# Final output phase: reordered row tiles scaled at evacuation, and a last residual step split into two feature tiles

A Trainium2 kernel in raw Bass, reviewed for correctness before it was run.

## The reference

~~~python
import jax, jax.numpy as jnp
from jax import lax
import numpy as np
D_MODEL = 2048
BATCH = 1
SEQ = 256
DEPTH = 2
DEC_BATCH = 8
DEC_SEQ = 8
PAST_LEN = 2048
PAGE_SIZE = 128
N_MIXERS = 2
N_DELTA_LAYERS = (DEPTH + 1) // N_MIXERS
N_POOL_LAYERS = DEPTH // N_MIXERS
EXPAND = 2
D_INNER = EXPAND * D_MODEL
HEAD_DIM = 128
N_QK_HEADS = D_MODEL // HEAD_DIM
N_V_HEADS = D_INNER // HEAD_DIM
QK_DIM = N_QK_HEADS * HEAD_DIM
CONV_WIDTH = 4
CONV_DIM = 2 * QK_DIM + D_INNER
DELTA_IN_DIM = CONV_DIM + D_INNER + 2 * N_V_HEADS
CHUNK = 64
POOL_WINDOWS = (2, 4, 8, 16)
N_POOL_GROUPS = len(POOL_WINDOWS)
POOL_GROUP_DIM = D_INNER // N_POOL_GROUPS
POOL_BUF = max(POOL_WINDOWS) - 1
NORM_EPS = 1e-6
kernel_name = 'hybrid_gated_delta_pool_decoder_step'
def rmsnorm(x, w):
    xf = x.astype(jnp.float32)
    y = xf * lax.rsqrt(jnp.mean(xf * xf, axis=-1, keepdims=True) + NORM_EPS)
    return (y * w.astype(jnp.float32)).astype(x.dtype)
def l2norm(x):
    return x * lax.rsqrt(jnp.sum(x * x, axis=-1, keepdims=True) + NORM_EPS)
def causal_conv(x, buf, w):
    t = x.shape[1]
    xp = jnp.concatenate([buf.astype(x.dtype), x], axis=1)
    y = w[0] * xp[:, 0:t]
    for j in range(1, CONV_WIDTH):
        y = y + w[j] * xp[:, j:j + t]
    return jax.nn.silu(y), xp[:, -(CONV_WIDTH - 1):].astype(buf.dtype)
def _to_chunks(a, n, c):
    b, t = a.shape[:2]
    a = jnp.pad(a, [(0, 0), (0, n * c - t)] + [(0, 0)] * (a.ndim - 2))
    a = a.reshape((b, n, c) + a.shape[2:])
    return jnp.transpose(a, (1, 0, 3, 2) + tuple(range(4, a.ndim)))
def gated_delta_rule(q, k, v, g, beta, s0):
    b, t, h, _ = q.shape
    dv = v.shape[-1]
    c = min(CHUNK, t)
    n = -(-t // c)
    q, k, v = _to_chunks(q, n, c), _to_chunks(k, n, c), _to_chunks(v, n, c)
    g, beta = _to_chunks(g, n, c), _to_chunks(beta, n, c)
    gc = jnp.cumsum(g, axis=-1)
    diff = gc[..., :, None] - gc[..., None, :]
    incl = jnp.tril(jnp.ones((c, c), dtype=bool))
    strict = jnp.tril(jnp.ones((c, c), dtype=bool), -1)
    decay_incl = jnp.exp(jnp.where(incl, diff, -jnp.inf))
    decay_strict = jnp.where(strict, decay_incl, 0.0)
    kb = k * beta[..., None]
    lmat = jnp.einsum('nbhcd,nbhed->nbhce', kb, k) * decay_strict
    eye = jnp.eye(c, dtype=jnp.float32)
    tmat = lax.linalg.triangular_solve(lmat + eye, jnp.broadcast_to(eye, lmat.shape),
                                       left_side=True, lower=True, unit_diagonal=True)
    u_base = jnp.einsum('nbhce,nbhef->nbhcf', tmat, v * beta[..., None])
    w_dec = jnp.einsum('nbhce,nbhed->nbhcd', tmat, kb * jnp.exp(gc)[..., None])
    qk = jnp.einsum('nbhcd,nbhed->nbhce', q, k) * decay_incl
    qg = q * jnp.exp(gc)[..., None]
    g_last = gc[..., -1]
    kdec = k * jnp.exp(g_last[..., None] - gc)[..., None]
    def step(s, xs):
        u_b, w_c, qg_c, qk_c, kd_c, gl = xs
        u = u_b - jnp.einsum('bhcd,bhde->bhce', w_c, s)
        o = jnp.einsum('bhcd,bhde->bhce', qg_c, s) + jnp.einsum('bhce,bhef->bhcf', qk_c, u)
        s = s * jnp.exp(gl)[..., None, None] + jnp.einsum('bhcd,bhce->bhde', kd_c, u)
        return s, o
    s_final, o = lax.scan(step, s0, (u_base, w_dec, qg, qk, kdec, g_last))
    o = jnp.transpose(o, (1, 0, 3, 2, 4)).reshape(b, n * c, h, dv)[:, :t]
    return o, s_final
def delta_mixer(h, s0, conv_buf, w_in, conv_w, a_log, dt_bias, o_norm_w, w_out):
    b, t, _ = h.shape
    proj = h @ w_in
    qkv, z, beta_raw, a_raw = jnp.split(
        proj, [CONV_DIM, CONV_DIM + D_INNER, CONV_DIM + D_INNER + N_V_HEADS], axis=-1)
    qkv, conv_new = causal_conv(qkv, conv_buf, conv_w)
    q, k, v = jnp.split(qkv.astype(jnp.float32), [QK_DIM, 2 * QK_DIM], axis=-1)
    rep = N_V_HEADS // N_QK_HEADS
    q = jnp.repeat(l2norm(q.reshape(b, t, N_QK_HEADS, HEAD_DIM)) * (HEAD_DIM ** -0.5), rep, axis=2)
    k = jnp.repeat(l2norm(k.reshape(b, t, N_QK_HEADS, HEAD_DIM)), rep, axis=2)
    v = v.reshape(b, t, N_V_HEADS, HEAD_DIM)
    beta = jax.nn.sigmoid(beta_raw.astype(jnp.float32))
    g = -jnp.exp(a_log.astype(jnp.float32)) * jax.nn.softplus(
        a_raw.astype(jnp.float32) + dt_bias.astype(jnp.float32))
    o, s_new = gated_delta_rule(q, k, v, g, beta, s0.astype(jnp.float32))
    o = rmsnorm(o, o_norm_w) * jax.nn.silu(z.astype(jnp.float32).reshape(b, t, N_V_HEADS, HEAD_DIM))
    out = o.reshape(b, t, D_INNER).astype(h.dtype) @ w_out
    return out, s_new.astype(s0.dtype), conv_new
def pool_mixer(h, buf, start_pos, w_in, w_group, scale, w_out):
    b, t, _ = h.shape
    proj = h @ w_in
    u, z = jnp.split(proj, [D_INNER], axis=-1)
    xp = jnp.concatenate([buf.astype(u.dtype), u], axis=1).astype(jnp.float32)
    cs = jnp.pad(jnp.cumsum(xp, axis=1), ((0, 0), (1, 0), (0, 0)))
    end = cs[:, POOL_BUF + 1:POOL_BUF + 1 + t]
    pos = start_pos + jnp.arange(t, dtype=jnp.int32)
    means = []
    for gi, win in enumerate(POOL_WINDOWS):
        sl = slice(gi * POOL_GROUP_DIM, (gi + 1) * POOL_GROUP_DIM)
        start = cs[:, POOL_BUF + 1 - win:POOL_BUF + 1 - win + t, sl]
        cnt = jnp.minimum(pos + 1, win).astype(jnp.float32)[None, :, None]
        means.append((end[..., sl] - start) / cnt)
    pooled = jnp.concatenate(means, axis=-1) - xp[:, POOL_BUF:]
    mixed = jnp.einsum('btgc,gcd->btgd', pooled.reshape(b, t, N_POOL_GROUPS, POOL_GROUP_DIM),
                       w_group.astype(jnp.float32)).reshape(b, t, D_INNER)
    y = mixed * scale.astype(jnp.float32) * jax.nn.silu(z.astype(jnp.float32))
    out = y.astype(h.dtype) @ w_out
    return out, xp[:, -POOL_BUF:].astype(buf.dtype)
def setup_inputs(seed: int = 0) -> dict:
    key = jax.random.key(seed)
    ks = jax.random.split(key, 20)
    f32 = jnp.float32
    nd, npl = N_DELTA_LAYERS, N_POOL_LAYERS
    dt = jnp.exp(jax.random.uniform(ks[7], (nd, N_V_HEADS), f32, np.log(1e-3), np.log(1e-1)))
    return {
        'x_prompt': jax.random.normal(ks[0], (BATCH, SEQ, D_MODEL), f32),
        'x_sample': jax.random.normal(ks[1], (DEC_BATCH, DEC_SEQ, D_MODEL), f32),
        'state_delta': 0.1 * jax.random.normal(ks[2], (nd, DEC_BATCH, N_V_HEADS, HEAD_DIM, HEAD_DIM), f32),
        'cache_conv': jax.random.normal(ks[3], (nd, DEC_BATCH, CONV_WIDTH - 1, CONV_DIM), f32),
        'cache_pool': jax.random.normal(ks[4], (npl, DEC_BATCH, POOL_BUF, D_INNER), f32),
        'norm_w': 1.0 + 0.02 * jax.random.normal(ks[5], (DEPTH, D_MODEL), f32),
        'final_norm_w': 1.0 + 0.02 * jax.random.normal(ks[6], (D_MODEL,), f32),
        'delta_w_in': jax.random.normal(ks[8], (nd, D_MODEL, DELTA_IN_DIM), f32) * D_MODEL ** -0.5,
        'delta_conv_w': jax.random.normal(ks[9], (nd, CONV_WIDTH, CONV_DIM), f32) * CONV_WIDTH ** -0.5,
        'delta_a_log': jnp.log(jax.random.uniform(ks[10], (nd, N_V_HEADS), f32, 1.0, 16.0)),
        'delta_dt_bias': dt + jnp.log(-jnp.expm1(-dt)),
        'delta_o_norm_w': 1.0 + 0.02 * jax.random.normal(ks[11], (nd, HEAD_DIM), f32),
        'delta_w_out': jax.random.normal(ks[12], (nd, D_INNER, D_MODEL), f32) * D_INNER ** -0.5,
        'pool_w_in': jax.random.normal(ks[13], (npl, D_MODEL, 2 * D_INNER), f32) * D_MODEL ** -0.5,
        'pool_w_group': jax.random.normal(ks[14], (npl, N_POOL_GROUPS, POOL_GROUP_DIM, POOL_GROUP_DIM), f32) * POOL_GROUP_DIM ** -0.5,
        'pool_scale': 1.0 + 0.02 * jax.random.normal(ks[15], (npl, D_INNER), f32),
        'pool_w_out': jax.random.normal(ks[16], (npl, D_INNER, D_MODEL), f32) * D_INNER ** -0.5,
    }
def reference(x_prompt, x_sample, state_delta, cache_conv, cache_pool, norm_w, final_norm_w,
              delta_w_in, delta_conv_w, delta_a_log, delta_dt_bias, delta_o_norm_w, delta_w_out,
              pool_w_in, pool_w_group, pool_scale, pool_w_out):
    bp = x_prompt.shape[0]
    s_zero = jnp.zeros((bp,) + state_delta.shape[2:], state_delta.dtype)
    c_zero = jnp.zeros((bp,) + cache_conv.shape[2:], cache_conv.dtype)
    p_zero = jnp.zeros((bp,) + cache_pool.shape[2:], cache_pool.dtype)
    hp, hs = x_prompt, x_sample
    sd_p, cc_p, cp_p, sd_s, cc_s, cp_s = [], [], [], [], [], []
    for i in range(DEPTH):
        j = i // N_MIXERS
        np_in, ns_in = rmsnorm(hp, norm_w[i]), rmsnorm(hs, norm_w[i])
        if i % N_MIXERS == 0:
            ws = (delta_w_in[j], delta_conv_w[j], delta_a_log[j], delta_dt_bias[j],
                  delta_o_norm_w[j], delta_w_out[j])
            op, sp, cp = delta_mixer(np_in, s_zero, c_zero, *ws)
            os_, ss, cs = delta_mixer(ns_in, state_delta[j], cache_conv[j], *ws)
            sd_p.append(sp); cc_p.append(cp); sd_s.append(ss); cc_s.append(cs)
        else:
            ws = (pool_w_in[j], pool_w_group[j], pool_scale[j], pool_w_out[j])
            op, pp = pool_mixer(np_in, p_zero, 0, *ws)
            os_, ps = pool_mixer(ns_in, cache_pool[j], PAST_LEN, *ws)
            cp_p.append(pp); cp_s.append(ps)
        hp = hp + op
        hs = hs + os_
    y_prompt = rmsnorm(hp, final_norm_w)
    y_sample = rmsnorm(hs, final_norm_w)
    new_state_delta_p = jnp.stack(sd_p)
    new_cache_conv_p = jnp.stack(cc_p)
    new_cache_pool_p = jnp.stack(cp_p)
    new_state_delta_s = jnp.stack(sd_s)
    new_cache_conv_s = jnp.stack(cc_s)
    new_cache_pool_s = jnp.stack(cp_s)
    return (y_prompt, y_sample, new_state_delta_p, new_cache_conv_p, new_cache_pool_p,
            new_state_delta_s, new_cache_conv_s, new_cache_pool_s)
_drawn_inputs = setup_inputs
def setup_inputs(seed=0):
    import zlib
    import numpy as np
    out = dict(_drawn_inputs(seed))
    spreads = {}
    factors = {'final_norm_w': 2.789, 'delta_o_norm_w': 4.822, 'pool_scale': 6.801}
    for name, (base, spread) in spreads.items():
        noise = np.random.default_rng([zlib.crc32(name.encode()), seed]).standard_normal(out[name].shape)
        drawn = base * np.exp(spread * noise) if base else spread * noise
        out[name] = __import__('jax').numpy.asarray(drawn.astype(out[name].dtype))
    for name, factor in factors.items():
        out[name] = (out[name] * factor).astype(out[name].dtype)
    return out
~~~

## The kernel before

This version passed the check below.

Parts that the change does not touch are left out, as marked.

~~~python
import concourse.bass as bass
from concourse import mybir
P = 128
NPT, NSEQ, SLEN = 256, 8, 8
T = NPT + NSEQ * SLEN
DM, DI = 2048, 4096
KT = DM // P
NH = DM // P
QKV = 2 * DM + DI
TAPS = 4
SW = SLEN + TAPS - 1
S_AT = NPT + TAPS - 1
CW = S_AT + NSEQ * SW
CV = CW - (TAPS - 1)
WINDOWS = (2, 4, 8, 16)
NG = len(WINDOWS)
PB = max(WINDOWS) - 1
PSW = SLEN + PB
PS_AT = PB + NPT
PW = PS_AT + NSEQ * PSW
EPS = 1e-6
NEG = -1e30
TILE_LEVELS = 5
BL = 32
S_LEVELS = 3
PK = 4
LEAD = 2
F32, F32R, U8 = mybir.dt.float32, mybir.dt.float32r, mybir.dt.uint8
ALU = mybir.AluOpType
ACT = mybir.ActivationFunctionType
HEADS = 4
OUT_A = HEADS + 12 * NH
POOL = OUT_A + 64
OUT_B = POOL + 40 * NG
EARLY = 6
J_POOL = 16
J_OUT_B = J_POOL + 12 * NG
V_SCALE, V_O = 3 * KT, 5 * KT
GC, NBETA, HBETA, NBE, EGC, DEC = (5 * k for k in range(6))
EGL = 30
def build(nc, x_prompt, x_sample, state_delta, cache_conv, cache_pool, norm_w, final_norm_w, delta_w_in,
# ... lines 42 to 165 left out
    ps = nc.alloc_psum_tensor("ps", [P, 8, 512], F32)
    D0, D1, D2, D3 = (ps[:, n, :] for n in (4, 5, 6, 7))
    ht_dram = nc.dram_tensor("ht_save", (P, KT * T), F32, kind="Internal").ap()
    gc_dram = nc.dram_tensor("gc_rows", (NH * 5, P), F32, kind="Internal").ap()
    sems = {}
    def E(name):
        if name not in sems:
            sems[name] = nc.alloc_semaphore(name)
# ... lines 174 to 178 left out
    ENG = ("pe", "act", "dve", "pool")
# ... lines 180 to 221 left out
    def split_lo(dve, n, slot, width=1024):
        dve.wait_ge(E("w_hi"), n + 1)
        nc.vector.tensor_tensor(wlo[:, slot, 0:width], wraw[:, slot, 0:width], whi[:, slot, 0:width].bitcast(F32),
                                ALU.subtract).then_inc(E("w_lo"), 1)
    def k_tile(slot, k_w, hi, lo, k_x, pair, first, last, halves=(0, 1)):
        mm = nc.tensor.matmul
        for h in halves:
# ... lines 229 to 234 left out
    X_BANKS = (4, 5, 6, 7, 1)
    BY_ACT = (0, 2, 4, 6) + tuple(range(8, KT))
    BY_DVE = (1, 3, 5, 7)
    def tile_bank(k):
        return ps[:, X_BANKS[k % 5], :]
    def tile_kept(eng, k):
        if k in BY_ACT:
            eng.wait_ge(E("act_tiles"), BY_ACT.index(k) + 1)
        else:
            eng.wait_ge(E("dve_tiles"), BY_DVE.index(k) + 1)
    sq_tok = convout[:].rearrange("p n c -> p (n c)")
    def delta_sp(sp):
        def two_blocks(slot, k0, c1, c2):
            dst = wraw[:, slot, :].rearrange("p (k c) -> p k c", k=PK)
            return ((dst[:, :, 0:P], w_in[:, k0:k0 + PK, bass.ds(c1, P)]),
# ... lines 250 to 266 left out
        def cache_rows(i):
            cc = cache_conv[0].rearrange("b r c -> (b r) c")
            for q, c0 in enumerate((i * P, i * P + DM, i * 256 + 2 * DM, i * 256 + (2 * DM + P))):
                sp.dma_start(cc_in[32 * q:32 * q + 24, :], cc[:, bass.ds(c0, P)]).then_inc(E("cc_landed"), 16)
        def head_piece(i, n, j):
            load(sp, n + j, j % 4, two_blocks(j, PK * j, i * P, i * P + DM) if j < 4 else
# ... lines 273 to 291 left out
        def cache_store(i):
            sp.wait_ge(E("cc_out"), i + 1)
            s_rows, p_rows = new_cc_s[0].rearrange("b r c -> (b r) c"), new_cc_p[0, 0]
            for q, c0 in enumerate((i * P, i * P + DM, i * 256 + 2 * DM, i * 256 + (2 * DM + P))):
                sp.dma_start(s_rows[:, bass.ds(c0, P)], cc_out[32 * q:32 * q + 24, :]).then_inc(E("cc_dma"), 16)
                sp.dma_start(p_rows[:, bass.ds(c0, P)], cc_out[32 * q + 24:32 * q + 27, :]).then_inc(E("cc_dma"), 16)
        for j in range(8):
            head_piece(0, HEADS, j)
# ... lines 300 to 358 left out
    def delta_pool(pool):
# ... lines 360 to 370 left out
        NB = P // SLEN
# ... lines 372 to 468 left out
    def delta_act(act):
        sc = nc.scalar
        def tile(k):
            act.wait_ge(E("tiles_t"), k + 1)
            sc.activation(ht[:, k, :], tile_bank(k)[:, 0:T], ACT.Copy).then_inc(E("act_tiles"), 1)
        act.wait_ge(E("consts"), 8)
        sc.activation(small[:, 63:64], ones[:, 0:1], ACT.Sqrt)
        for m, rows in enumerate((P, P, 64)):
            act.wait_ge(E(f"x_in{m}"), 16)
            sc.activation(sq_x[0:rows, DM * m:DM * m + DM], xtok[0:rows, m, :], ACT.Square,
                          accum_out=small[0:rows, 3 + m:4 + m]).then_inc(E("sumsq"), 1)
        tile(0)
        act.wait_ge(E("ms"), 1)
# ... lines 482 to 488 left out
        for k in range(KT):
# ... lines 490 to 494 left out
            if k == 8:
                act.wait_ge(E("act_tiles"), 12)
                act.wait_ge(E("dve_tiles"), 4)
                act.dma_start(ht_dram, ht[:].rearrange("p k t -> p (k t)")).then_inc(E("ht_saved"), 16)
            act.wait_ge(E("xnorm"), k + 1)
            sc.activation(xhi[:, k, :], sq[:, k % 4, :], ACT.Copy).then_inc(E("x_hi"), 1)
        split_hi(act, HEADS, 0)
# ... lines 502 to 506 left out
        act.wait_ge(E("g_in"), 3)
        sc.activation(gt[:], graw[:, :, 0:32], ACT.Tanh, scale=0.5).then_inc(E("g_act"), 1)
        act.wait_ge(E("g_in"), 4)
        sc.activation(ge[:], gy[:], ACT.Abs).then_inc(E("g_act"), 1)
        act.wait_ge(E("g_act"), 3)
        sc.activation(ge[:], ge[:], ACT.Exp, scale=-1.0).then_inc(E("g_act"), 1)
        act.wait_ge(E("g_act"), 4)
        sc.activation(ge[:], ge[:], ACT.Ln, bias=1.0).then_inc(E("g_act"), 1)
# ... lines 515 to 523 left out
        def qk_evac(i, used):
            act.wait_ge(E("w_used"), used)
            if loop_of(i):
                act.wait_ge(E("conv"), i * 16)
# ... lines 528 to 530 left out
        def v_evac(i, used):
            act.wait_ge(E("w_used"), used)
            if loop_of(i):
                act.wait_ge(E("conv"), i * 16)
# ... lines 535 to 537 left out
        def z_evac(i, used):
            act.wait_ge(E("z_half"), i + 1)
            if loop_of(i):
                act.wait_ge(E("gate"), i)
            sc.activation(zraw[:, 0, :], ps[:, 0, 0:T], ACT.Copy)
            act.wait_ge(E("w_used"), used)
            sc.activation(zraw[:, 1, :], ps[:, 1, 0:T], ACT.Copy).then_inc(E("z_evac"), 1)
        def cc_evac(i, bank):
            if loop_of(i):
                act.wait_ge(E("conv"), i * 16)
# ... lines 548 to 573 left out
        def silus(i):
            if loop_of(i):
                act.wait_ge(E("ksqs1"), i)
            act.wait_ge(E("conv"), i * 16 + 16)
            sc.activation(silu[:, 0:2, :], convout[:, 0:2, :], ACT.Tanh, scale=0.5).then_inc(E("tanh"), 1)
            sc.activation(silu[:, 2:4, :], convout[:, 2:4, :], ACT.Tanh, scale=0.5).then_inc(E("tanh"), 1)
            z_evac(i, i * 12 + (HEADS + 12))
            act.wait_ge(E("silu"), i + 1)
# ... lines 582 to 588 left out
        def delta(n, split, cached, store, next_silus, quarter, v_next, tail_next):
# ... lines 590 to 610 left out
            act.wait_ge(E("z_evac"), n)
            sc.activation(gate[:], zraw[:], ACT.Tanh, scale=0.5).then_inc(E("z_tanh"), 1)
            if quarter:
                split(1)
# ... lines 615 to 622 left out
            split(3)
            def diagonal(rows):
                act.wait_ge(E("y4"), n)
                for h in rows:
# ... lines 627 to 710 left out
        def out_split(j):
            split_hi(act, OUT_A + LEAD + j, (LEAD + j) % 4)
        act.wait_ge(E("w_used"), OUT_A)
        branch_hi(0)
        delta(NH, out_split, lambda: None, lambda: None, lambda: None, branch_hi, lambda: None, lambda: None)
    def delta_dve(dve):
        v = nc.vector
        def tile(k):
            dve.wait_ge(E("tiles_t"), k + 1)
            v.tensor_copy(ht[:, k, :], tile_bank(k)[:, 0:T]).then_inc(E("dve_tiles"), 1)
        tile(1)
        dve.wait_ge(E("sumsq"), 3)
        v.tensor_scalar(small[:, 0:2], small[:, 3:5], 1.0 / DM, EPS, ALU.mult, ALU.add)
        v.tensor_scalar(small[0:64, 2:3], small[0:64, 5:6], 1.0 / DM, EPS, ALU.mult, ALU.add).then_inc(E("ms"), 1)
        dve.wait_ge(E("rms"), 1)
        v.reciprocal(small[:, 9:11], small[:, 6:8])
# ... lines 727 to 736 left out
        v.tensor_copy(vecs[:, 0:V_SCALE], ps[:, 0, 320:320 + V_SCALE])
        v.tensor_scalar(vecs[:, V_SCALE:V_O + 1], ps[:, 0, 320 + V_SCALE:321 + V_O], 0.5, None, ALU.mult).then_inc(E("vecs"), 1)
        v.tensor_copy(rb[:], ps[:, 0, 0:T]).then_inc(E("rb"), 1)
        dve.wait_ge(E("rb"), 1)
        dve.wait_ge(E("vecs"), 1)
        def conv_table():
            cw = ps[:, 2, 0:256].rearrange("p (t n) -> p t n", t=TAPS)
            for q in range(2):
                v.tensor_copy(convw[:, :, q, :].rearrange("p h t -> p t h"), cw[:, :, NH * q:NH * q + NH])
            for q in range(2):
                last = v.tensor_copy(convw[:, :, 2 + q, :].rearrange("p h t -> p t h"),
                                     cw[:, :, 2 * NH:4 * NH].rearrange("p t (h v) -> p t h v", v=2)[:, :, :, q])
            last.then_inc(E("vecs"), 1)
        def low_x(k):
            dve.wait_ge(E("x_hi"), k + 1)
            v.tensor_tensor(xlo[:, k, :], sq[:, k % 4, :], xhi[:, k, :].bitcast(F32), ALU.subtract
                            ).then_inc(E("x_lo"), 1)
        for k in range(KT):
# ... lines 755 to 757 left out
            v.scalar_tensor_tensor(sq[:, k % 4, :], ht[:, k, :], vecs[:, k:k + 1], rb[:], ALU.mult, ALU.mult
                                   ).then_inc(E("xnorm"), 1)
            if k in (1, 3, 7, 11):
                n = (k + 1) // 4
# ... lines 762 to 765 left out
        split_lo(dve, HEADS, 0)
        dve.wait_ge(E("w_used"), 4)
        v.tensor_copy(gfeat[:], ps[:, 3, 0:T]).then_inc(E("g_in"), 1)
        split_lo(dve, HEADS + 1, 1)
# ... lines 770 to 818 left out
        dve.wait_ge(E("g_vec"), 7)
        v.tensor_scalar(blocks(gct[:], NH), table[:, :, GC:GC + 5], -1.0, None, ALU.mult).then_inc(E("g_vec"), 1)
        split_lo(dve, HEADS + 6, 2)
        dve.wait_ge(E("g_pe"), 4)
# ... lines 823 to 863 left out
        def delta(n, d, split, conv_next, weights_next, decays_next, silus_next, quarter):
# ... lines 865 to 874 left out
            dve.wait_ge(E("squares"), n * 2 - 1)
            v.tensor_scalar(small[:, 3:6], small[:, 57:60], 4 * EPS, None, ALU.add).then_inc(E("sums"), 1)
            v.tensor_copy(k_tok[:], blocks(D1[:, 0:384], 3)).then_inc(E("k_tok"), 1)
            if quarter:
# ... lines 879 to 884 left out
            for half in range(2):
                v.tensor_tensor(scaled[:, :, 2 * half:2 * half + 2], betas[:, :, 2 * half:2 * half + 2],
                                small[:, 21:23].rearrange("p (o c) -> p o c", o=1).to_broadcast([P, 2, 2]), ALU.mult)
            v.tensor_scalar(scaled[:, :, 4], betas[:, :, 4], small[:, 23:24], None, ALU.mult).then_inc(E("nb"), 1)
            dve.wait_ge(E("qkv_ps"), n * 3 - 1)
            dve.wait_ge(E("hb"), n)
# ... lines 891 to 924 left out
            for k in range(1, TILE_LEVELS + 1):
# ... lines 926 to 943 left out
                if k == 4:
                    dve.wait_ge(E("rqe"), n)
                    v.tensor_scalar(o_m[:, 4, :], D3[:, 384:512], small[:, 20:21], None, ALU.mult).then_inc(E("o4"), 1)
                if k < TILE_LEVELS:
                    dve.wait_ge(E("c_all"), 1)
# ... lines 949 to 1013 left out
            v.scalar_tensor_tensor(b[:, :, NPT:T], blocks(D1[:, 0:P], 2), vecs[:, V_O:V_O + 1], gate[:, :, NPT:T],
                                   ALU.mult, ALU.mult).then_inc(E("dve_round"), 1)
        for j in range(8, 10):
            split_lo(dve, HEADS + j, j % 4)
# ... lines 1018 to 1025 left out
        decay_exponents(0)
        v.tensor_copy(small[:, 62:63], ones[:, 0:1]).then_inc(E("dve_round"), 1)
        with dve.Fori(1, NH) as i:
            delta(i, i - 1, lambda j, i=i: split_lo(dve, i * 12 + (HEADS + LEAD + j), (LEAD + j) % 4),
                  lambda half, j, i=i: conv(i, half, j), lambda i=i: conv_weights(i), lambda i=i: decay_exponents(i),
                  lambda i=i: silus(i), None)
        def early_job(j):
            dve.wait_ge(E("w_used"), OUT_A + 4 * j + 4)
            dve.wait_ge(E("ht_in"), 16)
            tiles = ht[:, 2 * j:2 * j + 2, :]
# ... lines 1036 to 1046 left out
    def delta_pe(pe):
# ... lines 1048 to 1058 left out
        def gates_tile(k):
# ... lines 1060 to 1066 left out
            if k % 4 == 3:
                last.then_inc(E("w_used"), 1)
        for k in range(KT):
            if k >= 5:
# ... lines 1071 to 1088 left out
        pe.wait_ge(E("rb"), 1)
        def project(i, at, count):
            for p in range(at, at + count):
                job, k = p // KT, p % KT
# ... lines 1093 to 1104 left out
                elif k == KT - 1:
                    for h in range(2):
                        for kk in (KT - 2, KT - 1):
                            last = k_tile(slot, kk % PK, xhi, xlo, kk, job % 2, False, kk == KT - 1, (h,))
                        if h == 0:
                            last.then_inc(E("z_half"), 1)
                if k % PK == PK - 1:
                    last.then_inc(E("w_used"), 1)
        def cache_in(i, bank):
            tr(bank[:, 384:512], cc_in[:], ident[:]).then_inc(E("cc_t"), 1)
        def cache_out(i):
            pe.wait_ge(E("tail"), i + 1)
# ... lines 1117 to 1129 left out
        cache_in(0, D0)
        pe.wait_ge(E("vecs"), 2)
        project(0, 16, 4)
        pe.wait_ge(E("g_vec"), 3)
# ... lines 1134 to 1149 left out
        def delta(n, fill, first, cached_landed, cached_in, cached_out, cached_gone):
# ... lines 1151 to 1178 left out
            G = [(slice(h, h + BL), h) for h in range(0, P, BL)]
# ... lines 1180 to 1286 left out
            fill(None)
        def beside(i):
            at = [0]
            def fill(count):
                count = 48 - at[0] if count is None else count
                project(i, at[0], count)
# ... lines 1293 to 1301 left out
                pe.wait_ge(E("cc_evac"), i + 1)
                cache_out(i)
            def cached_gone(i=i):
                pe.wait_ge(E("cc_out"), i + 1)
            delta(i, fill, 4, cached_landed, cached_in, cached_out, cached_gone)
        def beside_last():
            at = [0]
            def fill(count):
                count = 48 - at[0] if count is None else count
                for p in range(at[0], at[0] + count):
                    job, k = p // KT, p % KT
                    if k == 0:
                        pe.wait_ge(E(f"free{job % 2}"), job // 2 + 1)
                        if job == 1:
                            pe.wait_ge(E("squares"), NH * 2)
                    if k % PK == 0:
                        pe.wait_ge(E("w_lo"), OUT_A + p // PK + 1)
                        pe.wait_ge(E("b_lo"), k // PK + 1)
                    last = k_tile((p // PK) % 4, k % PK, xhi, xlo, k, job % 2, k == 0, k == KT - 1)
                    if k % PK == PK - 1:
                        last.then_inc(E("w_used"), 1)
                at[0] += count
            return fill
        delta(NH, beside_last(), 0, lambda: None, lambda: None, lambda: None, lambda: None)
    def norm_root(act, r):
        act.wait_ge(E("ms"), r + 1)
        nc.scalar.activation(rb2[:], rb2[:], ACT.Sqrt).then_inc(E("rms"), 1)
    def norm_scale(dve, r):
        dve.wait_ge(E("ssum"), r)
        nc.vector.tensor_scalar(rb2[:], D0[:, 0:T], 1.0 / DM, EPS, ALU.mult, ALU.add).then_inc(E("ms"), 1)
        dve.wait_ge(E("rms"), r + 1)
        nc.vector.reciprocal(rb2[:], rb2[:]).then_inc(E("rinv"), 1)
        dve.wait_ge(E("rinv"), r + 1)
    def out_sp(sp, r, first, w3):
        for half in range(2):
            with sp.Fori((4, 0)[half] if r == 1 else 1 - half, 8) as j:
                for pc in range(4):
                    load(sp, j * 4 + (first + 32 * half + pc), pc, one_block(pc, w3, KT * half + PK * pc, j * 256))
        if r == 1:
            for pc in range(4):
                load(sp, first + 64 + pc, pc, one_block(pc, pw_in, PK * pc, 0))
        else:
            act0, dve0 = len(BY_ACT), len(BY_DVE)
            for name, count, g, c0, c1 in (("dve_tiles", dve0 + 5, 1, 0, 1024), ("act_tiles", act0 + 4, 0, 0, 1536),
                                           ("dve_tiles", dve0 + 7, 1, 1024, DM), ("act_tiles", act0 + 5, 0, 1536, DM),
                                           ("dve_tiles", dve0 + 8, 2, 0, 1024), ("act_tiles", act0 + 7, 2, 1024, DM)):
                sp.wait_ge(E(name), count)
                y = y_prompt[0, P * g:P * g + P, :] if g < 2 else y_sample.rearrange("b s c -> (b s) c")
                sp.dma_start(y[:, c0:c1], ytok[0:64 if g == 2 else P, g, c0:c1]).then_inc(E("rows_out"), 16)
            sp.wait_ge(E("rows_out"), 6 * 16)
            sp.wait_ge(E("cc_dma"), 128 * NH)
            sp.wait_ge(E("delta_out"), 48 * NH + 16)
            sp.wait_ge(E("cp_dma"), 32 * NH + 16)
    def out_pool(pool, r):
        for j in range(1, 7):
            pool.wait_ge(E("sqp"), 8 * (r - 1) + j + 1)
            if j > 1:
                pool.wait_ge(E("sq_sum"), 6 * (r - 1) + j - 1)
            nc.gpsimd.tensor_tensor(sacc[:], sacc[:], sqp[:, j % 2, :, :], ALU.add).then_inc(E("sq_sum"), 1)
    Y_BANKS = (5, 6, 7, 2, 3)
    def y_rows(n):
        s, g = n // 3, n % 3
        rows = 64 if g == 2 else P
        return ytok[0:rows, g, 512 * s:512 * s + 512], ps[0:rows, Y_BANKS[n % 5], :]
    def y_scale(g):
        return small[0:64 if g == 2 else P, 9 + g:10 + g]
    def out_act(act, r, first, job0):
        sc = nc.scalar
        def splits(n, count):
            for pc in range(count):
                split_hi(act, n + (first + LEAD + pc), (LEAD + pc) % 4)
        def branch_hi(ch):
            sc.activation(bhi[:, 4 * ch:4 * ch + 4, :], branch[:, KT + 4 * ch:KT + 4 * ch + 4, :], ACT.Copy
                          ).then_inc(E("b_hi"), 1)
        def square(j):
            act.wait_ge(E(f"free{j % 2}"), (job0 + 8) // 2 + j // 2 + 2)
            if j >= 3:
                act.wait_ge(E("sq_sum"), 6 * (r - 1) + j - 2)
            elif r == 2:
                act.wait_ge(E("ssum"), 1)
                act.wait_ge(E("cp_dma"), 32 * NH + 16)
            to = sqp[:, j % 2, :, :] if j else sacc[:]
            sc.activation(to, ht[:, 2 * j:2 * j + 2, :], ACT.Square).then_inc(E("sqp"), 1)
        def weighted(j):
            act.wait_ge(E("sqp"), 8 + j + 1)
            for k in range(2 * j, 2 * j + 2):
                sc.activation(ht[:, k, :], ht[:, k, :], ACT.Copy, scale=vecs[:, 2 * KT + k:2 * KT + k + 1]
                              ).then_inc(E("xnorm"), 1)
        def y_tile(n, scale=1.0):
            act.wait_ge(E("tiles_t"), KT + n + 1)
            to, bank = y_rows(n)
            sc.activation(to, bank, ACT.Copy, scale=scale).then_inc(E("act_tiles"), 1)
        def next_x(j):
            for k in range(2 * j, 2 * j + 2):
                sc.activation(xhi[:, k, :], ht[:, k, :], ACT.Copy, scale=vecs[:, KT + k:KT + k + 1]).then_inc(E("x_hi"), 1)
        if r == 1:
            splits(12, 4)
        else:
            with act.Fori(0, 4) as j:
                splits(j * 4, 4)
        for j in range(4, 8):
            splits(4 * j, 4)
            if j == 4 and r == 1:
                for e in ("pe", "dve", "pool"):
                    act.wait_ge(E(f"{e}_round"), NH + 1)
                act.wait_ge(E("delta_out"), 48 * NH + 16)
            if j == 4 and r == 2:
                for pair in range(2):
                    act.wait_ge(E(f"free{pair}"), job0 // 2 + 1)
            branch_hi(j - 4)
        for j in range(8):
            splits(32 + 4 * j, 2 if r == 2 and j == 7 else 4)
            if r == 2 and j == 7:
                sc.activation(small[:, 63:64], ones[:, 0:1], ACT.Sqrt)
                y_tile(0)
            square(j)
            if r == 1:
                next_x(j)
            else:
                weighted(j)
        if r == 2:
            y_tile(4)
            act.wait_ge(E("ms"), 3)
            sc.activation(small[:, 6:9], small[:, 0:3], ACT.Sqrt).then_inc(E("rms"), 1)
            y_tile(6)
            act.wait_ge(E("rinv"), 3)
            act.wait_ge(E("act_tiles"), len(BY_ACT) + 3)
            sc.activation(ytok[:, 0, 0:1536], ytok[:, 0, 0:1536], ACT.Copy, scale=y_scale(0)).then_inc(E("act_tiles"), 1)
            y_tile(9, y_scale(0))
            y_tile(8, y_scale(2))
            y_tile(11, y_scale(2))
    def out_dve(dve, r, first, job0):
        v = nc.vector
        def splits(n, count):
            for pc in range(count):
                split_lo(dve, n + (first + LEAD + pc), (LEAD + pc) % 4)
        def branch_lo(ch):
            dve.wait_ge(E("b_hi"), 8 * (r - 1) + 4 + ch + 1)
            v.tensor_tensor(blo[:, 4 * ch:4 * ch + 4, :], branch[:, KT + 4 * ch:KT + 4 * ch + 4, :],
                            bhi[:, 4 * ch:4 * ch + 4, :].bitcast(F32), ALU.subtract).then_inc(E("b_lo"), 1)
        def residual(half, j):
            if half == 1:
                dve.wait_ge(E(f"free{j % 2}"), job0 // 2 + j // 2 + 2)
            dve.wait_ge(E("w_used"), first + 32 * half + 4 * j + 4)
            dve.wait_ge(E("ht_in"), 32)
            tiles = ht[:, 2 * j:2 * j + 2, :]
            v.tensor_tensor(tiles, ps[:, 2 * (j % 2):2 * (j % 2) + 2, 0:T], tiles, ALU.add).then_inc(E(f"free{j % 2}"), 1)
        def next_x(j):
            for k in range(2 * j, 2 * j + 2):
                dve.wait_ge(E("x_hi"), KT + k + 1)
                v.scalar_tensor_tensor(xlo[:, k, :], ht[:, k, :], vecs[:, KT + k:KT + k + 1], xhi[:, k, :].bitcast(F32),
                                       ALU.mult, ALU.subtract).then_inc(E("x_lo"), 1)
        for j in range(3 if r == 1 else 0, 8):
            splits(4 * j, 4)
            if j >= 4:
                branch_lo(j - 4)
            residual(0, j)
        for j in range(8):
            splits(32 + 4 * j, 2 if r == 2 and j == 7 else 4)
            if r == 1 and j > 0:
                next_x(j - 1)
            residual(1, j)
        if r == 1:
            next_x(7)
        if r == 2:
            def y_tile(n, scale=1.0):
                dve.wait_ge(E("tiles_t"), KT + n + 1)
                to, bank = y_rows(n)
                v.tensor_scalar(to, bank, scale, None, ALU.mult).then_inc(E("dve_tiles"), 1)
            def y_part(g):
                rows = ytok[0:64 if g == 2 else P, g, 0:1024]
                v.tensor_scalar(rows, rows, y_scale(g), None, ALU.mult).then_inc(E("dve_tiles"), 1)
            for n in (1, 2, 3):
                y_tile(n)
            dve.wait_ge(E("ssum"), 2)
            v.tensor_scalar(small[:, 0:2], ps[:, 0:2, 0], 1.0 / DM, EPS, ALU.mult, ALU.add)
            v.tensor_scalar(small[0:64, 2:3], D0[0:64, 0:1], 1.0 / DM, EPS, ALU.mult, ALU.add).then_inc(E("ms"), 1)
            y_tile(5)
            dve.wait_ge(E("rms"), 3)
            v.reciprocal(small[:, 9:12], small[:, 6:9]).then_inc(E("rinv"), 1)
            dve.wait_ge(E("rinv"), 3)
            dve.wait_ge(E("dve_tiles"), len(BY_DVE) + 4)
            dve.wait_ge(E("act_tiles"), len(BY_ACT) + 2)
            y_part(1)
            y_tile(7, y_scale(1))
            y_tile(10, y_scale(1))
            y_part(2)
    def out_pe(pe, r, first, job0):
        mm = nc.tensor.matmul
        Y_FREE = {5: ("act_tiles", 1), 6: ("dve_tiles", 1), 7: ("dve_tiles", 2), 8: ("dve_tiles", 3),
                  9: ("act_tiles", 2), 10: ("dve_tiles", 4), 11: ("act_tiles", 3)}
        def turn(n):
            s, g = n // 3, n % 3
            pe.wait_ge(E("xnorm"), KT + 4 * s + 4)
            if n == 3:
                pe.wait_ge(E("free1"), job0 // 2 + 9)
            if n in Y_FREE:
                name, count = Y_FREE[n]
                pe.wait_ge(E(name), count + (len(BY_ACT) if name == "act_tiles" else len(BY_DVE)))
            rows = 64 if g == 2 else P
            b = ps[0:rows, Y_BANKS[n % 5], :]
            for q in range(4):
                last = nc.tensor.transpose(b[:, P * q:P * q + P], ht[:, 4 * s + q, P * g:P * g + rows], ident[:])
            last.then_inc(E("tiles_t"), 1)
        def job(j, jb, half, beside=None):
            hi, lo = ((xhi, xlo), (bhi, blo))[half]
            for pc in range(4):
                pe.wait_ge(E("w_lo"), j * 4 + (first + 32 * half + pc + 1))
                pe.wait_ge(E("b_lo"), 8 * (r - 1) + 4 * half + pc + 1)
                for k in range(4):
                    last = k_tile(pc, k, hi, lo, 4 * pc + k, jb, pc + k == 0, pc + k == 6)
                last.then_inc(E("w_used"), 1)
                if pc == 2 and beside:
                    beside()
        sum_groups = ((P, 0, 0), (P, 1, 1), (64, 2, 4))
        def early_sums():
            pe.wait_ge(E("sq_sum"), 12)
            for n, m, bank in sum_groups:
                for q in range(2):
                    mm(ps[0:n, bank, 0:1], sacc[:, q, P * m:P * m + n], ones[:, 0:1], start=q == 0, stop=False)
        for half in range(2):
            if half == 0 and r == 1:
                pe.wait_ge(E("free1"), job0 // 2 + 2)
                job(3, 1, half)
            with pe.Fori(2 if half == 0 and r == 1 else 0, 4 if half == 0 else 3) as i:
                for jb in range(2):
                    pe.wait_ge(E(f"free{jb}"), i + (job0 // 2 + 4 * half + 1))
                    job(i * 2 + jb, jb, half)
        pe.wait_ge(E("free0"), job0 // 2 + 4 + 4)
        job(6, 0, 1)
        pe.wait_ge(E("free1"), job0 // 2 + 4 + 4)
        job(7, 1, 1, early_sums if r == 2 else None)
        if r == 2:
            for n in range(6):
                turn(n)
            pe.wait_ge(E("sqp"), 16)
            for n, m, bank in sum_groups:
                for q in range(2):
                    last = mm(ps[0:n, bank, 0:1], sqp[:, 1, q, P * m:P * m + n], ones[:, 0:1], start=False, stop=q == 1)
            last.then_inc(E("ssum"), 1)
            for n in range(6, 12):
                turn(n)
            return
        pe.wait_ge(E("sq_sum"), 6 * r)
        mm(D0[:, 0:T], ones[:], sacc[:, 0, :], start=True, stop=False)
        mm(D0[:, 0:T], ones[:], sacc[:, 1, :], start=False, stop=False)
    def last_squares(pe, r):
        pe.wait_ge(E("sqp"), 8 * r)
        nc.tensor.matmul(D0[:, 0:T], ones[:], sqp[:, 1, 0, :], start=False, stop=False)
        nc.tensor.matmul(D0[:, 0:T], ones[:], sqp[:, 1, 1, :], start=False, stop=True).then_inc(E("ssum"), 1)
    def z_cols(gi, t):
        return t * 256 + (1024 * gi + DI)
    def mix_sp(sp):
        sp.dma_start(new_cp_s[0, :, 0:PB - SLEN, :], cache_pool[0, :, SLEN:PB, :]).then_inc(E("cp_dma"), 16)
        cp = cache_pool[0].rearrange("b r c -> (b r) c")
        for gi in range(NG):
            base = POOL + 40 * gi
            wg = pool_w_group[0, gi].rearrange("(k p) c -> p k c", p=P)
            def cached_and_z(t):
                sp.wait_ge(E("cp_t"), t + (4 * gi + 1))
                sp.dma_start(cp_in[0:NSEQ * PB, :], cp[:, bass.ds(t * 256 + 1024 * gi, 256)]).then_inc(E("cp_landed"), 16)
                for pc in range(4):
                    load(sp, t * 8 + (base + 4 + pc), pc, one_block(pc, pw_in, PK * pc, z_cols(gi, t)))
            with sp.Fori(0, 3) as t:
                cached_and_z(t)
                for pc in range(4):
                    load(sp, t * 8 + (base + 8 + pc), pc, one_block(pc, pw_in, PK * pc, t * 256 + (1024 * gi + 256)))
            cached_and_z(3)
            for q in range(8):
                load(sp, base + 32 + q, q % 4, one_block(q % 4, wg, PK * (q % 2), 256 * (q // 2)))
            for pc in range(4):
                c1 = 1024 * (gi + 1) if gi + 1 < NG else 0
                load(sp, base + 40 + pc, pc, one_block(pc, pw_in if gi + 1 < NG else pw_out, PK * pc, c1))
    def mix_pool(pool):
        gp = nc.gpsimd
        pool.wait_ge(E("w_used"), POOL)
        gp.memset(ubuf[:, :, 0:PB], 0.0).then_inc(E("mix_consts"), 1)
        for gi, win in enumerate(WINDOWS):
            for t in range(PB):
                gp.memset(rcount[:, gi, t:t + 1], 1.0 / min(t + 1, win))
        gp.memset(rcount[:, :, PB:PB + 1], 1.0).then_inc(E("mix_consts"), 1)
    def mix_act(act):
        sc = nc.scalar
        for c, name in enumerate(("ptail", "cp_out")):
            sc.activation(small[:, 8 + c:9 + c], ones[:, 0:1], ACT.Copy).then_inc(E(name), 1)
        def tile(gi, t):
# ... lines 1588 to 1605 left out
            act.wait_ge(E("pooled"), t + (g4 + 2))
            act.wait_ge(E("w_used"), base)
            sc.activation(phi[:, bass.ds(t * 2, 2), :], pooled[:], ACT.Copy).then_inc(E("p_hi"), 1)
            act.wait_ge(E("cp_o"), t + (g4 + 2))
# ... lines 1610 to 1617 left out
            act.wait_ge(E("zs"), t + (g4 + 1))
            sc.activation(ztanh[:], s2z[:, bass.ds(t * 2, 2), :], ACT.Tanh, scale=0.5).then_inc(E("ztanh"), 1)
        for gi in range(NG):
            base = POOL + 40 * gi
# ... lines 1622 to 1625 left out
            for q in range(8):
                split_hi(act, base + 32 + LEAD + q, (LEAD + q) % 4)
                if gi == NG - 1 and q % 2 == 1:
                    ch = q // 2
                    act.wait_ge(E("w_used"), base + 32)
                    sc.activation(xhi[:, 4 * ch:4 * ch + 4, :], branch[:, 4 * ch:4 * ch + 4, :], ACT.Copy).then_inc(E("b_hi"), 1)
    def mix_dve(dve):
# ... lines 1633 to 1635 left out
        def tile(gi, t):
# ... lines 1637 to 1643 left out
            if gi == 0 and isinstance(t, int):
                norm_scale(dve, 1)
            dve.wait_ge(E("w_used"), t * 8 + (base + 4))
            dve.wait_ge(E("ptail"), t + (g4 + 1))
            v.tensor_tensor(ubuf[:, :, PB:PS_AT], ps[:, 0:2, 0:NPT],
# ... lines 1649 to 1687 left out
            s2 = s2z[:, bass.ds(t * 2, 2), :]
            dve.wait_ge(E("w_used"), t * 8 + (base + 8))
            v.tensor_tensor(s2, ps[:, 2:4, 0:T], rb2[:].rearrange("p (o c) -> p o c", o=1).to_broadcast([P, 2, T]), ALU.mult
                            ).then_inc(E("zs"), 1)
            dve.wait_ge(E("zs"), t + (g4 + 1))
            v.tensor_copy(small[:, 0:1], ones[:, 0:1]).then_inc(E("free1"), 1)
            dve.wait_ge(E("ztanh"), t + (g4 + 1))
            v.scalar_tensor_tensor(s2, ztanh[:], 1.0, s2, ALU.add, ALU.mult).then_inc(E("s2z"), 1)
        for gi in range(NG):
# ... lines 1697 to 1701 left out
            for jb in range(4):
                for q in (2 * jb, 2 * jb + 1):
                    split_lo(dve, base + 32 + LEAD + q, (LEAD + q) % 4)
                if gi == NG - 1:
                    dve.wait_ge(E("b_hi"), 8 + jb + 1)
                    v.tensor_tensor(xlo[:, 4 * jb:4 * jb + 4, :], branch[:, 4 * jb:4 * jb + 4, :],
                                    xhi[:, 4 * jb:4 * jb + 4, :].bitcast(F32), ALU.subtract).then_inc(E("b_lo"), 1)
                dve.wait_ge(E("w_used"), base + 32 + 2 * jb + 2)
                for h in range(2):
                    k = 8 * gi + 2 * jb + h
                    last = v.scalar_tensor_tensor(branch[:, k, :], ps[:, 2 * (jb % 2) + h, 0:T],
                                                  vecs[:, V_SCALE + k:V_SCALE + k + 1], s2z[:, 2 * jb + h, :],
                                                  ALU.mult, ALU.mult)
                last.then_inc(E(f"free{jb % 2}"), 1)
    def mix_pe(pe):
        for c, name in enumerate(("cp_t", "cp_o")):
            nc.tensor.matmul(D3[:, c:c + 1], ident[:], ones[:, 0:1], start=True, stop=True).then_inc(E(name), 1)
        def tile(gi, t):
            base, g4, job = POOL + 40 * gi, 4 * gi, J_POOL // 2 + 6 * gi
            def pieces(q, count, pair):
                for pc in range(q, q + count):
                    pe.wait_ge(E("w_lo"), t * 8 + (base + pc + 1))
                    if gi == 0:
                        pe.wait_ge(E("x_lo"), KT + 4 * (pc % 4) + 4)
                    for k in range(4):
                        kk = 4 * (pc % 4) + k
                        last = k_tile(pc % 4, k, xhi, xlo, kk, pair, kk == 0, kk == KT - 1)
                    last.then_inc(E("w_used"), 1)
            pe.wait_ge(E("free0"), t + (job + 1))
            pieces(0, 2, 0)
# ... lines 1732 to 1739 left out
            pieces(2, 2, 0)
            pe.wait_ge(E("free1"), t + (job + 1))
            pieces(4, 2, 1)
            pe.wait_ge(E("ptail"), t + (g4 + 2))
# ... lines 1744 to 1748 left out
        for gi in range(NG):
# ... lines 1750 to 1755 left out
            for jb in range(4):
                pe.wait_ge(E(f"free{jb % 2}"), job + 4 + jb // 2 + 1)
                for pc in range(2):
                    pe.wait_ge(E("w_lo"), base + 32 + 2 * jb + pc + 1)
                    for k in range(4):
                        kk = 4 * pc + k
                        last = k_tile((2 * jb + pc) % 4, k, phi, plo, kk, jb % 2, kk == 0, kk == 7)
                    last.then_inc(E("w_used"), 1)
    with nc.Block() as block:
        @block.sync
# ... lines 1766 to 1794 left out
_INS = ("x_prompt", "x_sample", "state_delta", "cache_conv", "cache_pool", "norm_w", "final_norm_w", "delta_w_in",
        "delta_conv_w", "delta_a_log", "delta_dt_bias", "delta_o_norm_w", "delta_w_out", "pool_w_in", "pool_w_group",
        "pool_scale", "pool_w_out")
_OUTS = ((1, NPT, DM), (NSEQ, SLEN, DM), (1, 1, 2 * NH, P, P), (1, 1, TAPS - 1, QKV), (1, 1, PB, DI),
         (1, NSEQ, 2 * NH, P, P), (1, NSEQ, TAPS - 1, QKV), (1, NSEQ, PB, DI))
def kernel(**inputs):
# ... lines 1801 to 1806 left out
    for name in _INS:
        a = _np.ascontiguousarray(inputs[name])
        arrays[f"in_{name}_dram"] = a
        args.append(nc.dram_tensor(f"in_{name}_dram", a.shape, _mybir.dt.from_np(a.dtype), kind="ExternalInput").ap())
    for i, shape in enumerate(_OUTS):
        args.append(nc.dram_tensor(f"out_{i}_dram", shape, _mybir.dt.float32, kind="ExternalOutput").ap())
# ... lines 1813 to 1816 left out
~~~

## The change

The change shortens the tail after the last output-projection job. The residual add, square and weighting of the last two feature tiles are done one tile at a time, so work on tile 14 starts while the PE still accumulates tile 15. The final norm sums are issued right after those squares. The twelve output tiles are then evacuated alternately by ACT (even) and DVE (odd), already scaled by the inverse RMS, and each adjacent pair is stored as one 1024-column DMA.

~~~diff
--- before.py
+++ after.py
@@ -1340,15 +1340,14 @@
         if r == 1:
             for pc in range(4):
                 load(sp, first + 64 + pc, pc, one_block(pc, pw_in, PK * pc, 0))
         else:
-            act0, dve0 = len(BY_ACT), len(BY_DVE)
-            for name, count, g, c0, c1 in (("dve_tiles", dve0 + 5, 1, 0, 1024), ("act_tiles", act0 + 4, 0, 0, 1536),
-                                           ("dve_tiles", dve0 + 7, 1, 1024, DM), ("act_tiles", act0 + 5, 0, 1536, DM),
-                                           ("dve_tiles", dve0 + 8, 2, 0, 1024), ("act_tiles", act0 + 7, 2, 1024, DM)):
-                sp.wait_ge(E(name), count)
+            for n in range(0, 12, 2):
+                g, c0 = Y_ORDER[n][0], 512 * Y_ORDER[n][1]
+                sp.wait_ge(E("dve_tiles"), len(BY_DVE) + n // 2 + 1)
+                sp.wait_ge(E("act_tiles"), len(BY_ACT) + n // 2 + 1)
                 y = y_prompt[0, P * g:P * g + P, :] if g < 2 else y_sample.rearrange("b s c -> (b s) c")
-                sp.dma_start(y[:, c0:c1], ytok[0:64 if g == 2 else P, g, c0:c1]).then_inc(E("rows_out"), 16)
+                sp.dma_start(y[:, c0:c0 + 1024], ytok[0:64 if g == 2 else P, g, c0:c0 + 1024]).then_inc(E("rows_out"), 16)
             sp.wait_ge(E("rows_out"), 6 * 16)
             sp.wait_ge(E("cc_dma"), 128 * NH)
             sp.wait_ge(E("delta_out"), 48 * NH + 16)
             sp.wait_ge(E("cp_dma"), 32 * NH + 16)
@@ -1358,10 +1357,11 @@
             if j > 1:
                 pool.wait_ge(E("sq_sum"), 6 * (r - 1) + j - 1)
             nc.gpsimd.tensor_tensor(sacc[:], sacc[:], sqp[:, j % 2, :, :], ALU.add).then_inc(E("sq_sum"), 1)
     Y_BANKS = (5, 6, 7, 2, 3)
+    Y_ORDER = tuple((g, 2 * s + t) for s in range(2) for g in (2, 0, 1) for t in range(2))
     def y_rows(n):
-        s, g = n // 3, n % 3
+        g, s = Y_ORDER[n]
         rows = 64 if g == 2 else P
         return ytok[0:rows, g, 512 * s:512 * s + 512], ps[0:rows, Y_BANKS[n % 5], :]
     def y_scale(g):
         return small[0:64 if g == 2 else P, 9 + g:10 + g]
@@ -1372,8 +1372,18 @@
                 split_hi(act, n + (first + LEAD + pc), (LEAD + pc) % 4)
         def branch_hi(ch):
             sc.activation(bhi[:, 4 * ch:4 * ch + 4, :], branch[:, KT + 4 * ch:KT + 4 * ch + 4, :], ACT.Copy
                           ).then_inc(E("b_hi"), 1)
+        def last_square(q):
+            if q == 0:
+                act.wait_ge(E("dve_round"), NH + 2)
+                act.wait_ge(E("sq_sum"), 11)
+            else:
+                act.wait_ge(E("free1"), (job0 + 8) // 2 + 5)
+            sc.activation(sqp[:, 1, q, :], ht[:, 14 + q, :], ACT.Square).then_inc(E("sqp"), 1)
+            act.wait_ge(E("sqp"), 16 + q)
+            sc.activation(ht[:, 14 + q, :], ht[:, 14 + q, :], ACT.Copy, scale=vecs[:, 2 * KT + 14 + q:2 * KT + 15 + q]
+                          ).then_inc(E("xnorm"), 1)
         def square(j):
             act.wait_ge(E(f"free{j % 2}"), (job0 + 8) // 2 + j // 2 + 2)
             if j >= 3:
                 act.wait_ge(E("sq_sum"), 6 * (r - 1) + j - 2)
@@ -1386,12 +1396,12 @@
             act.wait_ge(E("sqp"), 8 + j + 1)
             for k in range(2 * j, 2 * j + 2):
                 sc.activation(ht[:, k, :], ht[:, k, :], ACT.Copy, scale=vecs[:, 2 * KT + k:2 * KT + k + 1]
                               ).then_inc(E("xnorm"), 1)
-        def y_tile(n, scale=1.0):
+        def y_tile(n):
             act.wait_ge(E("tiles_t"), KT + n + 1)
             to, bank = y_rows(n)
-            sc.activation(to, bank, ACT.Copy, scale=scale).then_inc(E("act_tiles"), 1)
+            sc.activation(to, bank, ACT.Copy, scale=y_scale(Y_ORDER[n][0])).then_inc(E("act_tiles"), 1)
         def next_x(j):
             for k in range(2 * j, 2 * j + 2):
                 sc.activation(xhi[:, k, :], ht[:, k, :], ACT.Copy, scale=vecs[:, KT + k:KT + k + 1]).then_inc(E("x_hi"), 1)
         if r == 1:
@@ -1412,25 +1422,22 @@
         for j in range(8):
             splits(32 + 4 * j, 2 if r == 2 and j == 7 else 4)
             if r == 2 and j == 7:
                 sc.activation(small[:, 63:64], ones[:, 0:1], ACT.Sqrt)
-                y_tile(0)
+                last_square(0)
+                last_square(1)
+                continue
             square(j)
             if r == 1:
                 next_x(j)
             else:
                 weighted(j)
         if r == 2:
-            y_tile(4)
             act.wait_ge(E("ms"), 3)
             sc.activation(small[:, 6:9], small[:, 0:3], ACT.Sqrt).then_inc(E("rms"), 1)
-            y_tile(6)
             act.wait_ge(E("rinv"), 3)
-            act.wait_ge(E("act_tiles"), len(BY_ACT) + 3)
-            sc.activation(ytok[:, 0, 0:1536], ytok[:, 0, 0:1536], ACT.Copy, scale=y_scale(0)).then_inc(E("act_tiles"), 1)
-            y_tile(9, y_scale(0))
-            y_tile(8, y_scale(2))
-            y_tile(11, y_scale(2))
+            for n in range(0, 12, 2):
+                y_tile(n)
     def out_dve(dve, r, first, job0):
         v = nc.vector
         def splits(n, count):
             for pc in range(count):
@@ -1459,46 +1466,41 @@
         for j in range(8):
             splits(32 + 4 * j, 2 if r == 2 and j == 7 else 4)
             if r == 1 and j > 0:
                 next_x(j - 1)
-            residual(1, j)
+            if r == 1 or j < 7:
+                residual(1, j)
         if r == 1:
             next_x(7)
         if r == 2:
-            def y_tile(n, scale=1.0):
+            def y_tile(n):
                 dve.wait_ge(E("tiles_t"), KT + n + 1)
                 to, bank = y_rows(n)
-                v.tensor_scalar(to, bank, scale, None, ALU.mult).then_inc(E("dve_tiles"), 1)
-            def y_part(g):
-                rows = ytok[0:64 if g == 2 else P, g, 0:1024]
-                v.tensor_scalar(rows, rows, y_scale(g), None, ALU.mult).then_inc(E("dve_tiles"), 1)
-            for n in (1, 2, 3):
-                y_tile(n)
+                v.tensor_scalar(to, bank, y_scale(Y_ORDER[n][0]), None, ALU.mult).then_inc(E("dve_tiles"), 1)
+            dve.wait_ge(E("free1"), job0 // 2 + 9 - 1)
+            dve.wait_ge(E("z_half"), NH + 1)
+            v.tensor_tensor(ht[:, 14, :], ps[:, 2, 0:T], ht[:, 14, :], ALU.add).then_inc(E("dve_round"), 1)
+            dve.wait_ge(E("w_used"), first + 64)
+            v.tensor_tensor(ht[:, 15, :], ps[:, 3, 0:T], ht[:, 15, :], ALU.add).then_inc(E("free1"), 1)
             dve.wait_ge(E("ssum"), 2)
             v.tensor_scalar(small[:, 0:2], ps[:, 0:2, 0], 1.0 / DM, EPS, ALU.mult, ALU.add)
             v.tensor_scalar(small[0:64, 2:3], D0[0:64, 0:1], 1.0 / DM, EPS, ALU.mult, ALU.add).then_inc(E("ms"), 1)
-            y_tile(5)
             dve.wait_ge(E("rms"), 3)
             v.reciprocal(small[:, 9:12], small[:, 6:9]).then_inc(E("rinv"), 1)
             dve.wait_ge(E("rinv"), 3)
-            dve.wait_ge(E("dve_tiles"), len(BY_DVE) + 4)
-            dve.wait_ge(E("act_tiles"), len(BY_ACT) + 2)
-            y_part(1)
-            y_tile(7, y_scale(1))
-            y_tile(10, y_scale(1))
-            y_part(2)
+            for n in range(1, 12, 2):
+                y_tile(n)
     def out_pe(pe, r, first, job0):
         mm = nc.tensor.matmul
-        Y_FREE = {5: ("act_tiles", 1), 6: ("dve_tiles", 1), 7: ("dve_tiles", 2), 8: ("dve_tiles", 3),
-                  9: ("act_tiles", 2), 10: ("dve_tiles", 4), 11: ("act_tiles", 3)}
         def turn(n):
-            s, g = n // 3, n % 3
+            g, s = Y_ORDER[n]
             pe.wait_ge(E("xnorm"), KT + 4 * s + 4)
             if n == 3:
                 pe.wait_ge(E("free1"), job0 // 2 + 9)
-            if n in Y_FREE:
-                name, count = Y_FREE[n]
-                pe.wait_ge(E(name), count + (len(BY_ACT) if name == "act_tiles" else len(BY_DVE)))
+            if n >= 5 and (n - 5) % 2 == 0:
+                pe.wait_ge(E("act_tiles"), len(BY_ACT) + (n - 5) // 2 + 1)
+            elif n >= 5:
+                pe.wait_ge(E("dve_tiles"), len(BY_DVE) + (n - 5) // 2 + 1)
             rows = 64 if g == 2 else P
             b = ps[0:rows, Y_BANKS[n % 5], :]
             for q in range(4):
                 last = nc.tensor.transpose(b[:, P * q:P * q + P], ht[:, 4 * s + q, P * g:P * g + rows], ident[:])
@@ -1507,10 +1509,17 @@
             hi, lo = ((xhi, xlo), (bhi, blo))[half]
             for pc in range(4):
                 pe.wait_ge(E("w_lo"), j * 4 + (first + 32 * half + pc + 1))
                 pe.wait_ge(E("b_lo"), 8 * (r - 1) + 4 * half + pc + 1)
-                for k in range(4):
-                    last = k_tile(pc, k, hi, lo, 4 * pc + k, jb, pc + k == 0, pc + k == 6)
+                if beside and pc == 3:
+                    for h in range(2):
+                        for k in range(4):
+                            last = k_tile(pc, k, hi, lo, 4 * pc + k, jb, False, k == 3, (h,))
+                        if h == 0:
+                            last.then_inc(E("z_half"), 1)
+                else:
+                    for k in range(4):
+                        last = k_tile(pc, k, hi, lo, 4 * pc + k, jb, pc + k == 0, pc + k == 6)
                 last.then_inc(E("w_used"), 1)
                 if pc == 2 and beside:
                     beside()
         sum_groups = ((P, 0, 0), (P, 1, 1), (64, 2, 4))
@@ -1531,16 +1540,15 @@
         job(6, 0, 1)
         pe.wait_ge(E("free1"), job0 // 2 + 4 + 4)
         job(7, 1, 1, early_sums if r == 2 else None)
         if r == 2:
-            for n in range(6):
-                turn(n)
-            pe.wait_ge(E("sqp"), 16)
-            for n, m, bank in sum_groups:
-                for q in range(2):
+            turn(0)
+            for q in range(2):
+                pe.wait_ge(E("sqp"), 16 + q)
+                for n, m, bank in sum_groups:
                     last = mm(ps[0:n, bank, 0:1], sqp[:, 1, q, P * m:P * m + n], ones[:, 0:1], start=False, stop=q == 1)
             last.then_inc(E("ssum"), 1)
-            for n in range(6, 12):
+            for n in range(1, 12):
                 turn(n)
             return
         pe.wait_ge(E("sq_sum"), 6 * r)
         mm(D0[:, 0:T], ones[:], sacc[:, 0, :], start=True, stop=False)
~~~

## The check

The check is the build for the chip, then a run in the instruction-level simulator with its race detector on. The run must end, and the outputs must be finite and agree with the reference within bounds. The ways it can end:

A. it passes
B. a data race: two accesses to the same memory (SBUF, PSUM or DRAM) that nothing orders, a PSUM bank conflict among them
C. a semaphore race: a wait that different increments can meet, or an increment or clear that is not ordered with a wait and can change what the wait sees
D. deadlock or hang: instructions wait on each other for ever, whether the build finds the cycle, the simulator stops, or the run times out
E. NaN or inf turns up in an output or on the way
F. wrong values: finite, but they differ from the reference by more than the check allows
G. a read of memory that was never written or still holds another tile's data, or an access out of bounds
H. the build refuses the kernel: no space, an operand or instruction that the hardware rules do not allow, or a check of the builder such as low-precision accumulation
I. the chip stops the program with an error

## The review, before the run

The numbers below take `job0 = 64` and `first = 420` for `r == 2`.

**Reused semaphores (riskiest).**
- `z_half` gets one PE increment per head, which matches `z_evac` waiting for `i + 1`, so it stands at 16. `job` adds one more only when `beside` is set, which is job 7 of round 2. `dve.wait_ge(E("z_half"), NH + 1)` therefore needs exactly that increment.
- `dve_round` gets 1 before the loop and 16 from `delta`, giving 17. The existing ACT wait for `NH + 1` agrees. The tile-14 add makes 18, which `last_square(0)` awaits.
- Some lines are hidden, so a further increment of either name cannot be excluded by sight. This place deserves the least trust.

**Split accumulation.**
- For `pc == 3`, half 0 runs k = 0..3 into bank 2 with stop at k = 3, then half 1 runs into bank 3. `start` is False throughout, so the partial sums from pc 0..2 survive.
- `z_half` rides on the last half-0 matmul and `w_used` on the last half-1 matmul (484 = `first + 64`). DVE reads bank 2 while PE writes bank 3, so the banks differ.
- `early_sums` still runs after pc 2. It uses banks 0, 1 and 4, and nothing else writes those banks until the closing matmuls.

**Residual on `ht` 14 and 15.**
- The half-0 add gave `free1` = 37. DVE waits for 40, its own residual 5, which covers that add.
- The tile-15 add makes `free1` 41. `last_square(1)` needs 36 + 5 = 41, and `turn(3)` needs 32 + 9 = 41 before writing bank 2. DVE order covers the earlier bank-2 read, and PE order covers bank 3 in `turn(4)`.

**`sqp` buffer and counts.**
- There are 8 increments in round 1 and 7 from j = 0..6, giving 15. The two halves make 16 and 17, and both ACT and PE wait for `16 + q`.
- Slot 1 was last read by Pool at j = 5, which makes `sq_sum` 11, and `last_square(0)` waits for 11. Half 1 is written while PE reads half 0, and these are disjoint columns.
- The in-place scaling waits for its own square to finish. `xnorm` ends at 16 + 14 + 2 = 32, the value that s = 3 needs.

**Bank rotation.**
- `Y_ORDER` gives (2,0),(2,1),(0,0),(0,1),(1,0),(1,1) and then the same groups with s = 2, 3.
- Turn n reuses the bank of tile n − 5. Turn 5 waits for `act_tiles` 13 (tile 0) and turn 6 for `dve_tiles` 5 (tile 1). Turns 7 to 11 wait for act 14, dve 6, act 15, dve 7 and act 16, which are tiles 2 to 6. All match the even/odd split.

**Norm chain and deadlock.**
- PE finishes job 7 with no wait on `last_square`. `early_sums` needs only `sq_sum` 12, hence `square(6)`. `turn(0)` needs `xnorm` 20, which is earlier ACT work.
- The chain is then `sqp` 16 and 17, `ssum` 2, `ms` 3, `rms` 3 and `rinv` 3, after which evacuation starts.
- Turns 1 to 4 need no evacuated tile, so both evacuators have input and turn 5 can proceed. No cycle appears.

**`ytok` and stores.**
- Every write to `ytok` now follows the `ssum`/`rms`/`rinv` chain, which joins PE, ACT, DVE and, through `sq_sum`, Pool. Any aliasing that was safe before remains safe.
- SP waits for the (n/2 + 1)-th tile on both engines. Tiles n and n + 1 share g and fill columns `c0:c0 + 1024`. Six stores give 96 on `rows_out`. No later in-place rescale touches a stored region.

**Shapes and numerics.**
- A 64-row transpose with `g == 2` was already used. The scale operand is cut to 64 rows to match.
- The result is still `ht * w * rinv`, with the scale moved to evacuation. Each tile is scaled once, and the two half-table rescales are gone.
- `Y_ORDER` is defined later in the text than `out_sp`, but in the same enclosing function and before the block calls it.

**Round 1.** `beside` is None, `residual(1, 7)` still runs, and `square` and `next_x` are unchanged.

Chances: A 89%, B 3%, C 1%, D 3%, E 0.5%, F 2%, G 0.5%, H 0.5%, I 0.5%.

Forecast: A

## The result

The version passed the check. It also gave the right result on a Trainium2 chip.

## Which parts matter

Each of these was run through the same check:

- the change without its part at lines 1463 to 1475 (from `residual(1, j)`) of the kernel before: deadlocked ("DeadlockException: Deadlock detected! / simulate(): machine quiescent with 46 timeline(s) still parked — deadlock: /   core 0 I-10565: parked on DeviceAcquire { device: Engine { engine: PE, component: WAIT_STAGE }, role: OTHER, parts: DeviceParts { mask: 65535, mode: 0 } }")

## Why

**The handoff of tile 14.** In code order, DVE adds tile 14 with `.then_inc(E("dve_round"), 1)`. ACT's `last_square(0)` waits for `NH + 2` = 18, and `dve_round` stood at 17 before that add, so in the lines shown only the add can release ACT. The add itself waits for `z_half` 17, which, in the lines shown, only the new PE increment can supply after the 16 per-head ones. That increment sits on the last half-0 matmul, so bank 2 is complete when DVE reads it.

**What the run without a part shows.** With lines 1463 to 1475 restored, `residual(1, j)` runs for j = 7 as well, the two tile adds are gone, and DVE calls `y_tile` for 1, 2, 3 before its `ssum` wait. That version deadlocked. By the code, ACT stops in `last_square(0)` at `dve_round` 18, with the count at 17 and nothing left to raise it. PE has done `turn(0)` and stops at `sqp` 16, which stands before `turn(1)` in its code. DVE reaches `y_tile(1)`, which needs `tiles_t` 18, while `turn(0)` left it at 17. So DVE waits for PE, PE for ACT, and ACT for an increment that no longer exists. The message names a parked PE instruction but no semaphore, so the assignment of waits is read from the code.

**Splitting the accumulation.** Both halves of `pc == 3` run with `first` False and `last` at k = 3, so the sums of pc 0 to 2 are kept. DVE reads bank 2 while PE writes bank 3. Passing `True` for `first` there would restart the sum at each of these k tiles and lose what pc 0 to 2 had summed (not run).

**Banks 0, 1 and 4 in the middle of job 7.** `early_sums` starts new groups in banks 0 and 1, which job 6 filled. It waits for `sq_sum` 12, which needs Pool's add of square 6, and `square(6)` waits for the `free0` increment of `residual(1, 6)`. The read of banks 0 and 1 therefore precedes the write. Job 7 accumulates in banks 2 and 3, which these starts do not touch.

**`sqp` slot 1.** Pool's add of square 5 reads it and brings `sq_sum` to 11. `last_square(0)` waits for 11. The `dve_round` wait before it orders the two as well, since PE raises `z_half` to 17 after `early_sums` has waited for `sq_sum` 12; a wait for 10 would not cover that read by itself, but the order would still hold through that path (not run).

**Order of sums and turns.** Every evacuated tile now needs `rinv`, which needs `ssum`. PE issues the closing sums after `turn(0)` and before `turn(5)`, the first turn that waits for an evacuated tile (`act_tiles` 13). Had PE kept `for n in range(6)` before the sums, `turn(5)` would wait for ACT's tile 0, ACT for `rinv`, and `rinv` for the sums standing behind `turn(5)` (not run).

**Banks and stores.** Tile n reuses the bank of tile n − 5. The parity test picks the right evacuator: turn 5 waits for tile 0, turn 6 for `dve_tiles` 5 (tile 1), and turn 11 for `act_tiles` 16 (tile 6). Bank 2 is taken by turn 3 only at `free1` 41, after both adds. Each store waits for one tile from each engine.

**Not settled.** The one partial run removes several lines together. It shows that the group is needed, not which line alone would hang. Every other slip above is argued from the code.

## On a chip

A simulator pass leaves open whether overlaps such as DVE reading bank 2 while PE writes bank 3 stay clean under real timing; the Trainium skill's page "PSUM — Partial Sum Buffer" says accesses to different banks run clean, and the reported Trainium2 run gave the right result. How much time the change saves rests on nothing shown.

## The review in hindsight

The forecast was right. The deciding steps were the counts: `dve_round` at 17 so that "The tile-14 add makes 18", and the remark that "Turns 1 to 4 need no evacuated tile, so both evacuators have input and turn 5 can proceed". The review gave least trust to the `z_half`/`dve_round` handoff, and the deadlock with that part restored confirms that the tail depends on that region.

One step was thin. For `early_sums` it said "nothing else writes those banks until the closing matmuls", which covers writers but not the reader: `residual(1, 6)` reads banks 0 and 1. The order exists, through `free0`, `square(6)` and `sq_sum` 12, but the review did not trace it. The change left that path as it was, so the conclusion stands.

## What to carry to other kernels

When a step is split so that another engine can start early, count the borrowed semaphore from its first increment and check that only the new producer can reach the new threshold. Producer and consumer edits must move together: here the run with the old DVE text against the new ACT and PE text deadlocked. When scaling moves into the evacuation, check that the work computing the scale is issued before the first instruction that waits for a freed bank.
